# A change to a kernel

A Trainium2 kernel in Tile for eight cores. Each change is traced through the code before it is run; then its result is given, and at the end why.

## The inputs

From the reference program:

~~~python
D_MODEL = 2048
BATCH = 1
SEQ = 512
DEPTH = 1
MIX_WIDTH = D_MODEL
ATTN_WIDTH = MIX_WIDTH // 2
LRU_WIDTH = MIX_WIDTH - ATTN_WIDTH
HEAD_DIM = 128
N_ATTN_HEADS = ATTN_WIDTH // HEAD_DIM
N_LRU_BLOCKS = 8
LRU_BLOCK = LRU_WIDTH // N_LRU_BLOCKS
CONV_WIDTH = 4
LRU_C = 8.0
Q_BLOCK = 128
D_FF = -(-8 * D_MODEL // (3 * 256)) * 256
IN_WIDTH = 3 * ATTN_WIDTH + 2 * LRU_WIDTH
RMS_EPS = 1e-6
kernel_name = "hymba_stickbreak_rglru_swiglu_sandwich"
_drawn_inputs = setup_float32
def setup_float32(seed: int = 0) -> dict:
    key = jax.random.key(0)
    ks = jax.random.split(key, 20)
    f32 = jnp.float32
    def normal(k, shape, fan_in):
        return jax.random.normal(k, shape, f32) * (fan_in ** -0.5)
    def gain(k, shape):
        return 1.0 + 0.02 * jax.random.normal(k, shape, f32)
    def small(k, shape):
        return 0.01 * jax.random.normal(k, shape, f32)
    x = jax.random.normal(ks[0], (BATCH, SEQ, D_MODEL), f32)
    u = jax.random.uniform(ks[10], (DEPTH, LRU_WIDTH), f32, 0.9, 0.999)
    a0 = u ** (1.0 / LRU_C)
    lru_lambda = jnp.log(a0) - jnp.log1p(-a0)
    return {
        "x": x,
        "pre_mix_norm": gain(ks[1], (DEPTH, D_MODEL)),
        "post_mix_norm": gain(ks[2], (DEPTH, D_MODEL)),
        "pre_ffn_norm": gain(ks[3], (DEPTH, D_MODEL)),
        "post_ffn_norm": gain(ks[4], (DEPTH, D_MODEL)),
        "w_in": normal(ks[5], (DEPTH, D_MODEL, IN_WIDTH), D_MODEL),
        "conv_w": normal(ks[6], (DEPTH, CONV_WIDTH, LRU_WIDTH), CONV_WIDTH),
        "conv_b": small(ks[7], (DEPTH, LRU_WIDTH)),
        "w_rgate": normal(ks[8], (DEPTH, N_LRU_BLOCKS, LRU_BLOCK, LRU_BLOCK), LRU_BLOCK),
        "b_rgate": small(ks[9], (DEPTH, LRU_WIDTH)),
        "w_igate": normal(ks[11], (DEPTH, N_LRU_BLOCKS, LRU_BLOCK, LRU_BLOCK), LRU_BLOCK),
        "b_igate": small(ks[12], (DEPTH, LRU_WIDTH)),
        "lru_lambda": lru_lambda,
        "attn_out_norm": gain(ks[13], (DEPTH, ATTN_WIDTH)),
        "lru_out_norm": gain(ks[14], (DEPTH, LRU_WIDTH)),
        "w_out": normal(ks[15], (DEPTH, MIX_WIDTH, D_MODEL), MIX_WIDTH),
        "w_ffn_gate": normal(ks[16], (DEPTH, D_MODEL, D_FF), D_MODEL),
        "w_ffn_up": normal(ks[17], (DEPTH, D_MODEL, D_FF), D_MODEL),
        "w_ffn_down": normal(ks[18], (DEPTH, D_FF, D_MODEL), D_FF),
    }
def setup_float32(seed=0):
    import zlib
    import numpy as np
    out = dict(_drawn_inputs(seed))
    spreads = {}
    factors = {'post_mix_norm': 3.351,
     'pre_ffn_norm': 3.552,
     'post_ffn_norm': 17.421,
     'b_rgate': 26.828,
     'b_igate': 8.0,
     'attn_out_norm': 15.42,
     'lru_out_norm': 16.86}
    for name, (base, spread) in spreads.items():
        noise = np.random.default_rng([zlib.crc32(name.encode()), seed]).standard_normal(out[name].shape)
        drawn = base * np.exp(spread * noise) if base else spread * noise
        out[name] = __import__('jax').numpy.asarray(drawn.astype(out[name].dtype))
    for name, factor in factors.items():
        out[name] = (out[name] * factor).astype(out[name].dtype)
    return out
def setup_inputs():
    return {k: jnp.asarray(v).astype(jnp.bfloat16) for k, v in setup_float32(0).items()}
~~~

## The kernel

This version passes the check below. Parts that the changes do not touch are left out, as marked.

~~~python
import concourse.bass as bass
from concourse import mybir
from contextlib import ExitStack
BF = mybir.dt.bfloat16
F32 = mybir.dt.float32
I32 = mybir.dt.int32
ACT = mybir.ActivationFunctionType
ALU = mybir.AluOpType
AX = mybir.AxisListType.X
ALL = ("core_a", "core_b", "hbm")
GROUPS = [list(range(8))]
EPS = 1e-6
GELU_K = 0.7978845608028654
def input_shard_spec():
    return {
        "pre_ffn_norm": (None, ALL),
        "w_out": (None, None, ALL),
        "w_ffn_gate": (None, None, ALL),
        "w_ffn_up": (None, None, ALL),
        "w_ffn_down": (None, None, ALL),
        "conv_w": (None, None, ALL),
        "conv_b": (None, ALL),
# ... lines 23 to 32 left out
def kernel(tc, ins, outs):
# ... lines 34 to 37 left out
    V = nc.vector
    S = nc.scalar
    PE = nc.tensor
    SP = nc.sync
    def hold(later, earlier, why):
        tc.add_manual_dep(later.ins, earlier.ins.name,
                          mybir.DependencyInfo(mybir.DependencyClass.Sync, mybir.DependencyReason.DATA), reason=why)
    with ExitStack() as top:
        top.enter_context(tc.manual_schedule())
        P = top.enter_context(tc.sbuf_pool(name="perm", bufs=1))
        w_gu = P.tile([128, 16, 1472], BF, name="w_gu")
        XT = [P.tile([128, 8, 512], BF, name=f"XT{h}") for h in range(2)]
        x1m = P.tile([128, 4, 256], BF, name="x1m")
        xcol = P.tile([128, 4, 256], BF, name="xcol")
        YB = [P.tile([128, 4160], BF, name=f"Y{h}") for h in range(2)]
        Y = [t[:, 0:4096].rearrange("p (b r f) -> p b r f", b=2, r=8) for t in YB]
        M = [P.tile([128, 8, 512], BF, name=f"M{h}") for h in range(2)]
        MS = [P.tile([128, 8, 4], BF, name=f"MS{h}") for h in range(2)]
        MG = [P.tile([128, 8, 8], BF, name=f"MG{h}") for h in range(2)]
        YS = [P.tile([128, 8, 8], BF, name=f"YS{h}") for h in range(2)]
        mgd = P.tile([128, 4, 256], BF, name="mgd")
        g1bc = P.tile([128, 256], BF, name="g1bc")
        g3bc = P.tile([128, 256], BF, name="g3bc")
        vec = P.tile([128, 10], F32, name="vec")
        gown = P.tile([128, 6], F32, name="gown")
        ident = P.tile([128, 128], BF, name="ident")
        ones1 = P.tile([128, 1], BF, name="ones1")
        onesb = P.tile([128, 128], BF, name="onesb")
        sxx = P.tile([128, 4], F32, name="sxx")
        halfc = P.tile([128, 8], F32, name="halfc")
        epsc = P.tile([128, 1], F32, name="epsc")
        tiny = P.tile([128, 1], F32, name="tiny")
        lnhalf = P.tile([128, 1], F32, name="lnhalf")
        g12 = P.tile([128, 2], F32, name="g12")
        R1 = P.tile([128, 256], BF, name="R1")
        R2 = [P.tile([128, 256], F32, name=f"R2_{h}") for h in range(2)]
        r1 = [P.tile([128, 2], F32, name=f"r1_{h}") for h in range(2)]
        hmsg = P.tile([128, 5, 256], BF, name="hmsg0")
        hmix = [P.tile([64, 256], BF, name=f"hmix{h}") for h in range(2)]
        PS = top.enter_context(tc.psum_pool(name="ps", bufs=1))
        def acc(name, shape=(128, 256), dt=F32):
            return PS.tile(list(shape), dt, name=name, tag="acc", bufs=5)
        def tpb(name, shape, dt=BF):
            return PS.tile(list(shape), dt, name=name, tag="tp", bufs=3)
        ph1 = ExitStack()
        A = ph1.enter_context(tc.sbuf_pool(name="phaseA", bufs=1))
        w_out_sb = [A.tile([128, 8, 256], BF, name=f"w_out{i}") for i in range(2)]
        wing = {n: A.tile([128, 16, 128], BF, name=f"w_{n}") for n in "xgqkv"}
        gidx = {"q": 0, "k": 1, "v": 2, "x": 3, "g": 4}
        xg = [A.tile([128, 8, 516], BF, name=f"xg{h}") for h in range(2)]
        msgX = [A.tile([128, 516], BF, name=f"msgX{h}") for h in range(2)]
        Rbc = A.tile([128, 512], F32, name="Rbc")
        negones = A.tile([128, 128], BF, name="negones")
        Ltri = A.tile([128, 128], BF, name="Ltri")
        zeros = A.tile([128, 128], BF, name="zeros")
        maskT = A.tile([128, 128], BF, name="maskT")
        rcol = A.tile([128, 4], F32, name="rcol")
        hb = A.tile([128, 2], F32, name="hb")
        la = A.tile([128, 4], F32, name="la")
        c4 = A.tile([128, 2], F32, name="c4")
        dcw = A.tile([128, 4, 128], BF, name="dcw")
        wr = A.tile([128, 128], BF, name="wr")
        wi = A.tile([128, 128], BF, name="wi")
        rowA = [A.tile([2 + 2 * i, 128], BF, name=f"rowA{i}") for i in range(2)]
        rowG = A.tile([16, 128], BF, name="rowG")
        gmix = A.tile([128, 16], F32, name="gmix")
        sq0 = A.tile([128, 2, 4], F32, name="sq0")
        xf = w_gu[:].rearrange("p k f -> p (k f)")[:, 16 * 1472 - 4096:16 * 1472].rearrange("p (t f) -> p t f", t=2)
        xj = w_gu[:].rearrange("p k f -> p (k f)")[:, 16 * 1472 - 6144:16 * 1472 - 4096].rearrange("p (t c f) -> p t c f", t=2, c=2)
        rowB = A.tile([10, 128], BF, name="rowB")
        qT = A.tile([128, 512], BF, name="qT")
        kT = A.tile([128, 512], BF, name="kT")
        vt = A.tile([128, 4, 128], BF, name="vt")
        xl = A.tile([128, 3 + 512], BF, name="xl")
        ph0 = ExitStack()
        cc = ph0.enter_context(tc.collective(replica_groups=GROUPS, shared_outs=[t[:] for t in (*xg, *XT, *Y, *YS, *M, *MS, *MG)], sems=16))
        sX, sY, sM, sF = cc.sems[0:2], cc.sems[2:4], cc.sems[4:6], cc.sems[6:8]
        sS, sZ, sL = cc.sems[8:10], cc.sems[10:12], cc.sems[12:14]
        sG = cc.sems[14:16]
        def load_x(eng, pid, h):
            eng.dma_start(out=xcol[:, 2 * h:2 * h + 2, :], in_=x[0, h * 256:(h + 1) * 256, bass.ds(pid * 256, 256)].rearrange("(t p) f -> p t f", p=128))
        def load_xf(c):
            SP.dma_start(out=xf[:, :, c * 512:(c + 1) * 512], in_=x[0, 0:256, c * 512:(c + 1) * 512].rearrange("(t p) f -> p t f", p=128))
        load_xf(0)
        pid_a = S.partition_id()
        SP.dma_start(out=rowG[:], in_=ins["pre_mix_norm"][0, :].rearrange("(k p) -> k p", p=128))
        for c in range(1, 4):
            load_xf(c)
        load_x(S, pid_a, 1)
        S.dma_start(out=rowA[0][:], in_=ins["pre_mix_norm"][0, bass.ds(pid_a * 256, 256)].rearrange("(k p) -> k p", p=128))
        for k0 in (0, 8):
            S.dma_start(out=wing["x"][:, k0:k0 + 8, :], in_=ins["w_in"][0, k0 * 128:k0 * 128 + 1024, bass.ds(pid_a * 128 + gidx["x"] * 1024, 128)]
                        .rearrange("(k p) f -> p k f", p=128))
        pid_s = SP.partition_id()
        SP.dma_start(out=rowA[1][0:2, :], in_=ins["pre_ffn_norm"][0, :].rearrange("(k p) -> k p", p=128))
        SP.dma_start(out=rowA[1][2:4, :], in_=ins["post_mix_norm"][0, :].rearrange("(k p) -> k p", p=128))
        S.preload_act_table_set("natural_log_exp_and_others")
        V.memset(onesb[:], 1.0)
        V.memset(negones[:], -1.0)
        V.memset(zeros[:], 0.0)
        V.memset(lnhalf[:], -0.6931471805599453)
        V.memset(halfc[:], -0.5)
        V.memset(epsc[:], EPS)
        V.memset(tiny[:], 1e-19)
        V.memset(ones1[:], 1.0)
        V.memset(xl[:, 0:3], 0.0)
        g.affine_select(out=ident[:], in_=onesb[:], pattern=[[-1, 128]], compare_op=ALU.is_equal,
                        fill=0.0, base=0, channel_multiplier=1)
        g.affine_select(out=Ltri[:], in_=negones[:], pattern=[[-1, 128]], compare_op=ALU.is_gt,
                        fill=0.0, base=0, channel_multiplier=1)
        g.affine_select(out=maskT[:], in_=zeros[:], pattern=[[1, 128]], compare_op=ALU.is_gt,
                        fill=-1e30, base=0, channel_multiplier=-1)
        g.dma_start(out=rowB[0:4, :], in_=ins["conv_w"][0, :, :])
        for i, n in ((7, "lru_lambda"), (8, "attn_out_norm"), (9, "lru_out_norm"), (4, "conv_b"), (5, "b_rgate"), (6, "b_igate")):
            g.dma_start(out=rowB[i:i + 1, :], in_=ins[n][0:1, :])
        T = ph1.enter_context(tc.sbuf_pool(name="temps", bufs=1))
        def load_w(n, after=None, k0=0, k1=16):
            d = SP.dma_start(out=wing[n][:, k0:k1, :], in_=ins["w_in"][0, k0 * 128:k1 * 128, bass.ds(pid_s * 128 + gidx[n] * 1024, 128)]
                             .rearrange("(k p) f -> p k f", p=128))
            for a in after or ():
                hold(d, a, "load behind an exchange")
        def load_wo(i, after=None, k0=0, k1=8):
            d = SP.dma_start(out=w_out_sb[i][:, k0:k1, :], in_=ins["w_out"][0, i * 1024 + k0 * 128:i * 1024 + k1 * 128, :].rearrange("(k p) f -> p k f", p=128))
            for a in after or ():
                hold(d, a, "load behind an exchange")
        pieces = [("w_ffn_gate", 0, 320, 0), ("w_ffn_up", 256, 512, 320), ("w_ffn_up", 0, 256, 576),
                  ("w_ffn_gate", 320, 704, 832), ("w_ffn_up", 448, 704, 1216)]
        def load_gu(p, k0, k1, after=None):
            n, a, b, o = pieces[p]
            d = SP.dma_start(out=w_gu[:, k0:k1, o:o + b - a],
                             in_=ins[n][0, k0 * 128:k1 * 128, a:b].rearrange("(k p) f -> p k f", p=128))
            if after is not None:
                hold(d, after, "load behind an exchange")
# ... lines 171 to 176 left out
        def hs(h):
            return slice(h * 256, (h + 1) * 256)
        def rsqrt_pool(dst, src, n):
            g.tensor_tensor(out=dst, in0=src, in1=halfc[:, 0:n], op=ALU.pow)
        def rows_to_cols(row, n, dst):
            ps = tpb("rows", (128, n))
            PE.transpose(ps[:], row[0:n, :], ident[0:n, 0:n])
            V.tensor_copy(dst[:, 0:n], ps[:])
        def conv_weights():
            for k in range(4):
                (V if k % 2 == 0 else g).tensor_scalar(out=dcw[:, k, :], in0=ident[:], scalar1=cw[:, k:k + 1], scalar2=None, op0=ALU.mult)
        def small_vectors(part):
            if part == 0:
                S.activation(out=la[:, 0:1], in_=lam, func=ACT.Abs)
                S.activation(out=la[:, 1:2], in_=la[:, 0:1], func=ACT.Exp, scale=-1.0)
                S.activation(out=la[:, 2:3], in_=la[:, 1:2], func=ACT.Ln, bias=1.0)
                return
            V.tensor_scalar(out=hb[:], in0=vec[:, 5:7], scalar1=0.5, scalar2=None, op0=ALU.mult)
            V.scalar_tensor_tensor(out=la[:, 3:4], in0=lam, scalar=0.0, in1=la[:, 2:3], op0=ALU.min, op1=ALU.subtract)
            V.tensor_scalar(out=c4[:, 0:1], in0=la[:, 3:4], scalar1=4.0, scalar2=None, op0=ALU.mult)
            V.tensor_scalar(out=c4[:, 1:2], in0=la[:, 3:4], scalar1=8.0, scalar2=None, op0=ALU.mult)
            V.tensor_tensor(out=g12[:], in0=gown[:, 4:6], in1=g2own, op=ALU.mult)
        def x_squares(h, eng):
            for t in range(2):
                jx = ltile("junk", BF, bufs=3)
                acc_ = msgX[h][:, 512 + 2 * t:514 + 2 * t].bitcast(F32)
                xv = xcol[:, 2 * h + t, :]
                if eng[t] == "a":
                    S.activation(out=jx[:], in_=xv, func=ACT.Square, accum_out=acc_)
                else:
                    V.scalar_tensor_tensor(out=jx[:], in0=xv, scalar=1.0, in1=xv, op0=ALU.mult, op1=ALU.mult, accum_out=acc_)
        def warm(n):
            wp = tpb("warm", (128, 512), F32)
            for _ in range(n):
                PE.matmul(wp[:], onesb[:], onesb[:].unsqueeze(1).to_broadcast([128, 4, 128]), start=True, stop=True)
        xtp = {}
        def x_transpose(h):
            if h == 0:
                xt0 = tpb("xt0", (128, 512))
            for j in range(2):
                xtp[h, j] = acc(f"xtp{h}{j}", (128, 256), BF) if h else xt0[:, j * 256:(j + 1) * 256]
                for t in range(2):
                    PE.transpose(xtp[h, j][:, t * 128:(t + 1) * 128], xcol[:, 2 * h + t, j * 128:(j + 1) * 128], ident[:])
        def x_chunk(c):
            ps = acc(f"xf{c}", (128, 4, 256), BF)
            for k in range(4):
                for t in range(2):
                    PE.transpose(ps[:, k, t * 128:(t + 1) * 128], xf[:, t, (4 * c + k) * 128:(4 * c + k + 1) * 128], ident[:])
            return ps
        def x_evac(c, ps):
            for k in range(4):
                kt = 4 * c + k
                o = xg[0][:, kt // 2, (kt % 2) * 256:(kt % 2) * 256 + 256]
                if k % 2 == 0:
                    V.tensor_scalar(out=o, in0=ps[:, k, :], scalar1=gmix[:, kt:kt + 1], scalar2=None, op0=ALU.mult)
                else:
                    S.activation(out=o, in_=ps[:, k, :], func=ACT.Copy, scale=gmix[:, kt:kt + 1])
        def x_sq(c):
            for t in range(2):
                jx = xj[:, t, c % 2, :]
                xv = xf[:, t, c * 512:(c + 1) * 512]
                if t == 0:
                    V.scalar_tensor_tensor(out=jx, in0=xv, scalar=1.0, in1=xv, op0=ALU.mult, op1=ALU.mult, accum_out=sq0[:, t, c:c + 1])
                else:
                    S.activation(out=jx, in_=xv, func=ACT.Square, accum_out=sq0[:, t, c:c + 1])
        def x_send(h):
            a = S.activation(out=msgX[h][:, 256:512], in_=xtp[h, 1][:], func=ACT.Copy, scale=gown[:, 1:2])
            d = V.tensor_scalar(out=msgX[h][:, 0:256], in0=xtp[h, 0][:], scalar1=gown[:, 0:1], scalar2=None, op0=ALU.mult)
            cc.remote_dma_broadcast_einops(xg[h][:].bitcast(I32), msgX[h][:].bitcast(I32), remote_sem=sX[h], repeat="R p f -> S p R f")
            return a, d
        def x_ffn(h):
            for j in range(2):
                V.tensor_scalar(out=msgM[h][:].rearrange("p (t j f) -> p j t f", t=2, j=2)[:, j], in0=xtp[h, j][:].rearrange("p (t f) -> p t f", t=2), scalar1=gown[:, 2 + j:3 + j], scalar2=None, op0=ALU.mult)
        def x_ffn_send(h):
            cc.remote_dma_broadcast_einops(XT[h][:].bitcast(I32), msgM[h][:].bitcast(I32), remote_sem=sF[h], repeat="R p f -> S p R f")
        dgx = {}
        def row_scale(h, part):
            c = slice(2 * h, 2 * h + 2)
            if part == 0:
                V.tensor_reduce(out=sxx[:, c], in_=xg[h][:, :, 512:516].bitcast(F32).rearrange("p r f -> p f r") if h else sq0[:], axis=AX, op=ALU.add)
                if h == 0:
                    S.activation(out=rcol[:, c], in_=sxx[:, c], func=ACT.Ln, scale=1.0 / 2048, bias=epsc[:])
                    S.activation(out=rcol[:, c], in_=rcol[:, c], func=ACT.Exp, scale=-0.5)
                else:
                    V.tensor_scalar(out=rcol[:, c], in0=sxx[:, c], scalar1=1.0 / 2048, scalar2=EPS, op0=ALU.mult, op1=ALU.add)
                    g.tensor_tensor(out=rcol[:, c], in0=rcol[:, c], in1=halfc[:, 0:2], op=ALU.pow)
            elif part == 1:
                dgx[h] = T.tile([128, 2, 128], BF, name="dgx")
                for t in range(2):
                    V.tensor_scalar(out=dgx[h][:, t, :], in0=ident[:], scalar1=rcol[:, 2 * h + t:2 * h + t + 1], scalar2=None, op0=ALU.mult)
            else:
                psr = tpb("psr", (128, 256), F32)
                PE.matmul(psr[:], onesb[:], dgx[h][:].rearrange("p t f -> p (t f)"), start=True, stop=True)
                V.tensor_copy(Rbc[:, hs(h)], psr[:])
        def project(n, h, ps=None, k0=0, k1=16, order=tuple(range(16))):
            if ps is None:
                ps = acc(f"p{n}{h}")
            for i in range(k0, k1):
                kt = order[i]
                PE.matmul(ps[:], wing[n][:, kt, :], xg[h][:, kt // 2, (kt % 2) * 256:(kt % 2) * 256 + 256], start=i == 0, stop=i == 15)
            return ps
        def evac_x(h, ps):
            V.tensor_tensor(out=xl[:, 3 + h * 256:3 + (h + 1) * 256], in0=ps[:], in1=Rbc[:, hs(h)], op=ALU.mult)
        def evac_q(h, ps):
            V.scalar_tensor_tensor(out=qT[:, hs(h)], in0=ps[:], scalar=128.0 ** -0.5, in1=Rbc[:, hs(h)], op0=ALU.mult, op1=ALU.mult)
        def evac_k(h, ps):
            V.tensor_tensor(out=kT[:, hs(h)], in0=ps[:], in1=Rbc[:, hs(h)], op=ALU.mult)
        def project_v(ps, h, t, k0=0, k1=16):
            for kt in range(k0, k1):
                PE.matmul(ps, xg[h][:, kt // 2, (kt % 2) * 256 + t * 128:(kt % 2) * 256 + (t + 1) * 128], wing["v"][:, kt, :], start=kt == 0, stop=kt == 15)
        def evac_v(ps, h, t, act=False):
            if act:
                S.activation(out=vt[:, 2 * h + t, :], in_=ps, func=ACT.Copy, scale=rcol[:, 2 * h + t:2 * h + t + 1])
                return
            V.tensor_scalar(out=vt[:, 2 * h + t, :], in0=ps, scalar1=rcol[:, 2 * h + t:2 * h + t + 1], scalar2=None, op0=ALU.mult)
        def ltile(name, dt=F32, bufs=1):
            return T.tile([128, 256], dt, name=name, tag=name, bufs=bufs)
        def conv(h):
            ps = acc("conv")
            for k in range(4):
                PE.matmul(ps[:], dcw[:, k, :], xl[:, k + h * 256:k + h * 256 + 256], start=k == 0, stop=k == 3)
            return ps
        def conv_out(ps):
            xc = ltile("xc", BF, bufs=2)
            V.tensor_scalar(out=xc[:], in0=ps[:], scalar1=convb, scalar2=None, op0=ALU.add)
            return xc
        def gates_mm(xc, gr=None, gi=None):
            if gr is None:
                gr, gi = acc("gr"), acc("gi")
            PE.matmul(gr[:], wr[:], xc[:], start=True, stop=True)
            PE.matmul(gi[:], wi[:], xc[:], start=True, stop=True)
            return gr, gi
        def gates_act(gr, gi, xc):
            tr, ti, av, th, a2 = ltile("tr"), ltile("ti"), ltile("av"), ltile("th"), ltile("a2")
            S.activation(out=tr[:], in_=gr[:], func=ACT.Tanh, scale=0.5, bias=hb[:, 0:1])
            S.activation(out=ti[:], in_=gi[:], func=ACT.Tanh, scale=0.5, bias=hb[:, 1:2])
            S.activation(out=a2[:], in_=tr[:], func=ACT.Exp, scale=c4[:, 1:2], bias=c4[:, 1:2])
            S.activation(out=th[:], in_=tr[:], func=ACT.Tanh, scale=c4[:, 0:1], bias=c4[:, 0:1])
            S.activation(out=av[:], in_=tr[:], func=ACT.Exp, scale=c4[:, 0:1], bias=c4[:, 0:1])
            return av, th, ti, a2
        def gates_v(th, ti, a2, xc):
            V.scalar_tensor_tensor(out=th[:], in0=a2[:], scalar=1.0, in1=th[:], op0=ALU.add, op1=ALU.mult)
            V.scalar_tensor_tensor(out=ti[:], in0=ti[:], scalar=1.0, in1=xc[:], op0=ALU.add, op1=ALU.mult)
        def gelu_in(h, ps, gl, g3):
            V.tensor_tensor(out=gl[:], in0=ps[:], in1=Rbc[:, hs(h)], op=ALU.mult)
            S.activation(out=g3[:], in_=gl[:], func=ACT.Square)
        def gelu_u(gl, g3):
            V.scalar_tensor_tensor(out=g3[:], in0=g3[:], scalar=1.0 / 0.044715, in1=gl[:], op0=ALU.add, op1=ALU.mult)
            V.tensor_scalar(out=g3[:], in0=g3[:], scalar1=-80.0 / (2 * 0.044715 * GELU_K), scalar2=None, op0=ALU.max)
        def gelu_act(gl, g3):
            S.activation(out=g3[:], in_=g3[:], func=ACT.Exp, scale=-2.0 * 0.044715 * GELU_K)
            S.activation(out=g3[:], in_=g3[:], func=ACT.Ln, bias=1.0)
            S.activation(out=g3[:], in_=g3[:], func=ACT.Exp, scale=-1.0)
        hst = {}
        def scan_act(th):
            S.activation(out=th[:], in_=th[:], func=ACT.Ln, scale=-1.0, bias=tiny[:])
            S.activation(out=th[:], in_=th[:], func=ACT.Exp, scale=0.5, bias=lnhalf[:])
        def scan_b(th, ti):
            g.tensor_tensor(out=ti[:], in0=ti[:], in1=th[:], op=ALU.mult)
        def scan_v(h, av, ti):
            hst[h] = ltile("hst", bufs=2)
            V.tensor_tensor_scan(out=hst[h][:], data0=av[:], data1=ti[:], initial=0.0 if h == 0 else hst[0][:, 255:256],
                                 op0=ALU.mult, op1=ALU.add)
        def lru_out(h, gl):
            yl = ltile("yl", bufs=2)
            V.tensor_tensor(out=yl[:], in0=hst[h][:], in1=gl[:], op=ALU.mult)
            return yl
# ... lines 344 to 347 left out
        NCOL = [[384], [512, 384]]
        def scores(h, b):
            z = tpb(f"z{h}{b}", (128, 512), F32)
            for kb, q0, q1, c0 in lay[h][b]:
                diag = q0 == kb * 128
                PE.matmul(z[:, c0:c0 + q1 - q0], kT[:, kb * 128:(kb + 1) * 128], qT[:, q0:q1], start=True, stop=not diag)
                if diag:
                    PE.matmul(z[:, c0:c0 + 128], ident[:], maskT[:], start=False, stop=True)
            return z
        def softplus(h, b, z, pool):
            n = NCOL[h][b]
            az = pool.tile([128, n], F32, name=f"az{h}{b}")
            S.activation(out=az[:], in_=z[:, 0:n], func=ACT.Abs)
            S.activation(out=az[:], in_=az[:], func=ACT.Exp, scale=-1.0)
            S.activation(out=az[:], in_=az[:], func=ACT.Ln, bias=1.0)
            return az
        def logs(h, b, z, az, pool):
            n = NCOL[h][b]
            sp = pool.tile([128, n], BF, name=f"sp{h}{b}")
            lb = pool.tile([128, n], F32, name=f"lb{h}{b}")
            V.scalar_tensor_tensor(out=sp[:], in0=z[:, 0:n], scalar=0.0, in1=az[:], op0=ALU.max, op1=ALU.add)
            def log_beta():
                V.scalar_tensor_tensor(out=lb[:], in0=z[:, 0:n], scalar=0.0, in1=az[:], op0=ALU.min, op1=ALU.subtract)
                return lb
            return sp, log_beta
        def suffix(h, b, sps):
            s = tpb(f"s{h}{b}", (128, 512), F32)
            flat = [(bb, e) for bb in range(len(lay[h])) for e in lay[h][bb]]
            for kb, q0, q1, c0 in lay[h][b]:
                later = [(bb, e) for bb, e in flat if e[0] > kb]
                PE.matmul(s[:, c0:c0 + q1 - q0], Ltri[:], sps[b][:, c0:c0 + q1 - q0], start=True, stop=not later)
                for j, (bb, (jb, p0, p1, d0)) in enumerate(later):
                    PE.matmul(s[:, c0 + p0 - q0:c0 + q1 - q0], negones[:], sps[bb][:, d0:d0 + p1 - p0],
                              start=False, stop=j == len(later) - 1)
            return s
        def weights(h, b, s, lb, pool):
            n = NCOL[h][b]
            W = pool.tile([128, n], BF, name=f"W{h}{b}")
            V.tensor_tensor(out=lb[:], in0=s[:, 0:n], in1=lb[:], op=ALU.add)
            S.activation(out=W[:], in_=lb[:], func=ACT.Exp)
            return W
        def attn_out(h, Ws):
            yps = tpb(f"y{h}", (128, 256), F32)
            flat = [(b, e) for b in range(len(lay[h])) for e in lay[h][b]]
            for i, (b, (kb, q0, q1, c0)) in enumerate(flat):
                PE.matmul(yps[:, q0 - h * 256:q1 - h * 256], vt[:, kb, :], Ws[b][:, c0:c0 + q1 - q0],
                          start=i == 0, stop=i == len(flat) - 1)
            return yps
        msgY = [T.tile([128, 512], BF, name=f"msgY{h}") for h in range(2)]
        msgZ = [T.tile([128, 8], BF, name=f"msgZ{h}") for h in range(2)]
        msgM = [T.tile([128, 512], BF, name=f"msgM{h}") for h in range(2)]
        msgS = [T.tile([128, 12], BF, name=f"msgS{h}") for h in range(2)]
        sqt = {}
        def lru_msg(h, yl, gl, g3):
            sqt[h] = T.tile([128, 2, 256], BF, name="sq", bufs=2)
            d = V.scalar_tensor_tensor(out=msgY[h][:, 256:512], in0=yl[:], scalar=glr, in1=g3[:], op0=ALU.mult, op1=ALU.mult)
            cc.remote_dma_broadcast_einops(Y[h][:, 1].bitcast(I32), msgY[h][:, 256:512].bitcast(I32), remote_sem=sL[h], repeat="R p f -> S p R f")
            return d
        def lru_squares(h, yl, gl, g3):
            g.tensor_tensor(out=gl[:], in0=yl[:], in1=g3[:], op=ALU.mult)
            S.activation(out=sqt[h][:, 1, :], in_=gl[:], func=ACT.Square)
        def attn_msg(h, yps):
            d = V.tensor_scalar(out=msgY[h][:, 0:256], in0=yps[:], scalar1=gat, scalar2=None, op0=ALU.mult)
            q = S.activation(out=sqt[h][:, 0, :], in_=yps[:], func=ACT.Square)
            cc.remote_dma_broadcast_einops(Y[h][:, 0].bitcast(I32), msgY[h][:, 0:256].bitcast(I32), remote_sem=sY[h], repeat="R p f -> S p R f")
            return q
        def attn_sums(h):
            sps = tpb("sps", (128, 4), F32)
            for t in range(2):
                for br in (1, 0):
                    PE.matmul(sps[:, 2 * t + br:2 * t + br + 1], sqt[h][:, br, t * 128:(t + 1) * 128], ones1[:], start=True, stop=True)
            d = V.tensor_copy(msgZ[h][:].bitcast(F32), sps[:])
            cc.remote_dma_broadcast_einops(YS[h][:].bitcast(I32), msgZ[h][:].bitcast(I32), remote_sem=sZ[h], repeat="R p f -> S p R f")
            return d
        def branch_rstd(h):
            st = T.tile([128, 4], F32, name="st", bufs=2)
            r = V.tensor_reduce(out=st[:], in_=YS[h][:].bitcast(F32).rearrange("p r f -> p f r"), axis=AX, op=ALU.add)
            V.tensor_scalar(out=st[:], in0=st[:], scalar1=1.0 / 1024, scalar2=EPS, op0=ALU.mult, op1=ALU.add)
            g.tensor_tensor(out=st[:], in0=st[:], in1=halfc[:, 0:4], op=ALU.pow)
            return st, r
        def mix_mm(h, t, br, mps, k0=0, k1=8):
            for r in range(k0, k1):
                PE.matmul(mps[:, br * 256:(br + 1) * 256], Y[h][:, br, r, t * 128:(t + 1) * 128], w_out_sb[br][:, r, :], start=r == 0, stop=r == 7)
        ms_ = {}
        def mix_rows(h, t, mps, st):
            ma = ltile("ma", bufs=2)
            S.activation(out=ma[:], in_=mps[:, 0:256], func=ACT.Copy, scale=st[:, 2 * t:2 * t + 1])
            m = ltile("m", BF, bufs=2)
            V.scalar_tensor_tensor(out=m[:], in0=mps[:, 256:512], scalar=st[:, 2 * t + 1:2 * t + 2], in1=ma[:], op0=ALU.mult, op1=ALU.add)
            ms_[t] = m
        def stats_m(h):
            mst = msgS[h][:].bitcast(F32)
            for t in range(2):
                j1 = ltile("junk", BF, bufs=3)
                S.activation(out=j1[:], in_=ms_[t][:], func=ACT.Square, accum_out=mst[:, t:t + 1])
            cc.remote_dma_broadcast_einops(MS[h][:].bitcast(I32), msgS[h][:, 0:4].bitcast(I32), remote_sem=sS[h], repeat="R p f -> S p R f")
        def stats_g(h, parts=(0, 1)):
            mst = msgS[h][:].bitcast(F32)
            def cross(t):
                j3 = ltile("junk", BF, bufs=3)
                return V.scalar_tensor_tensor(out=j3[:], in0=mgd[:, 2 * h + t, :], scalar=1.0, in1=xcol[:, 2 * h + t, :], op0=ALU.mult,
                                              op1=ALU.mult, accum_out=mst[:, 2 + t:3 + t])
            if 0 in parts:
                for t in range(2):
                    mg = mgd[:, 2 * h + t, :]
                    (V if t == 0 else g).tensor_tensor(out=mg, in0=ms_[t][:], in1=g1bc[:], op=ALU.mult)
                    j2 = ltile("junk", BF, bufs=3)
                    S.activation(out=j2[:], in_=mg, func=ACT.Square, accum_out=mst[:, 4 + t:5 + t])
                cross(0)
            if 1 in parts:
# ... lines 458 to 460 left out
        def mix_send(h, t):
            mtp = tpb("mtp", (128, 256))
            for j in range(2):
                PE.transpose(mtp[:, j * 128:(j + 1) * 128], ms_[t][:, j * 128:(j + 1) * 128], ident[:])
            for j in range(2):
                c = t * 256 + j * 128
                d = V.tensor_scalar(out=msgM[h][:, c:c + 128], in0=mtp[:, j * 128:(j + 1) * 128], scalar1=g12[:, j:j + 1], scalar2=None, op0=ALU.mult)
            c = slice(t * 256, (t + 1) * 256)
            cc.remote_dma_broadcast_einops(M[h][:, :, c].bitcast(I32), msgM[h][:, c].bitcast(I32), remote_sem=sM[h], repeat="R p f -> S p R f")
            return d
        s3t = {}
        def ffn_scale1(h):
            s3 = P.tile([128, 6], F32, name="s3", tag="s3", bufs=2)
            s3t[h] = s3
            first = V.tensor_reduce(out=s3[:, 0:2], in_=MS[h][:].bitcast(F32).rearrange("p r f -> p f r"), axis=AX, op=ALU.add)
            u = P.tile([128, 4], F32, name="u", tag="u", bufs=2)
            V.tensor_scalar(out=u[:, 0:2], in0=s3[:, 0:2], scalar1=1.0 / 2048, scalar2=EPS, op0=ALU.mult, op1=ALU.add)
            g.tensor_tensor(out=r1[h][:], in0=u[:, 0:2], in1=halfc[:, 0:2], op=ALU.pow)
            return first
        def ffn_scale1b(h):
            row_bcast(row_diag(r1[h]), R1)
        def row_diag(col):
            dg = P.tile([128, 2, 128], BF, name="dgb", tag="dgb", bufs=1)
            for t in range(2):
                V.tensor_scalar(out=dg[:, t, :], in0=ident[:], scalar1=col[:, t:t + 1], scalar2=None, op0=ALU.mult)
            return dg
        def row_bcast(dg, dst, act=False):
            rps = tpb("rps", (128, 256), F32)
            PE.matmul(rps[:], onesb[:], dg[:].rearrange("p t f -> p (t f)"), start=True, stop=True)
            if act:
                S.copy(dst[:], rps[:])
            else:
                V.tensor_copy(dst[:], rps[:])
        def combine(h, eng, *parts):
            views = []
            for r, js in parts:
                mv = M[h][:, r, :].rearrange("p (t j f) -> p t j f", t=2, j=2)[:, :, js, :]
                xv = XT[h][:, r, :].rearrange("p (t j f) -> p t j f", t=2, j=2)[:, :, js, :]
                views.append((mv, xv, js.stop - js.start))
            for mv, xv, n in views:
                eng.tensor_tensor(out=mv, in0=mv, in1=R1[:].rearrange("p (t f) -> p t f", t=2).unsqueeze(2).to_broadcast([128, 2, n, 128]), op=ALU.mult)
            for mv, xv, n in views:
                d = eng.tensor_tensor(out=mv, in0=mv, in1=xv, op=ALU.add)
            return d
        def x1_own(h):
            for t in range(2):
                V.scalar_tensor_tensor(out=x1m[:, 2 * h + t, :], in0=mgd[:, 2 * h + t, :], scalar=r1[h][:, t:t + 1],
                                       in1=xcol[:, 2 * h + t, :], op0=ALU.mult, op1=ALU.add)
        def ffn_scale2(h):
# ... lines 510 to 512 left out
            u = P.tile([128, 4], F32, name="u", tag="u", bufs=2)
# ... lines 514 to 522 left out
            return u
        def gcol(i):
            return 128 * i if i < 2 else 832 + 128 * (i - 2)
        def ucol(i):
            return 576 + 128 * i if i < 2 else (320 + 64 if i == 2 else 1216 + 128 * (i - 3))
        MIX = 256
        J2 = slice(0, 2)
        def gu_group(h, cols, names, k0=0, k1=16, ps=None):
            if ps is None:
                ps = [acc(f"{n}{h}") for n in names]
            for kt in range(k0, k1):
                for p_, c in zip(ps, cols):
                    PE.matmul(p_[:], w_gu[:, kt, c:c + 128], M[h][:, kt // 2, :].rearrange("p (t j f) -> p j t f", t=2, j=2)[:, kt % 2], start=kt == 0, stop=kt == 15)
            return ps
        def swiglu(h, gp, up, dst, lo=0, n=128):
            gs = P.tile([128, 256], F32, name="gs", tag="gs", bufs=2)
            us = P.tile([128, 256], BF, name="us", tag="us", bufs=2)
            V.tensor_tensor(out=gs[:n, :], in0=gp, in1=R2[h][0:n, :], op=ALU.mult)
            S.activation(out=gs[:n, :], in_=gs[:n, :], func=ACT.Silu)
            V.tensor_tensor(out=us[:n, :], in0=up, in1=R2[h][lo:lo + n, :], op=ALU.mult)
            return g.tensor_tensor(out=dst, in0=gs[:n, :], in1=us[:n, :], op=ALU.mult)
        ps = x_chunk(0)
        rows_to_cols(rowG, 16, gmix)
        x_evac(0, ps)
        x_sq(0)
        warm(2)
        ps1 = x_chunk(1)
        x_evac(1, ps1)
        warm(2)
        x_sq(1)
        ps2 = x_chunk(2)
        x_evac(2, ps2)
        x_transpose(1)
        rows_to_cols(rowA[0], 2, gown[:, 0:2])
        x_squares(1, "va")
        sent_x1 = x_send(1)
        x_sq(2)
        warm(2)
        d_wr = SP.dma_start(out=wr[:], in_=ins["w_rgate"][0, 0, :, :])
        SP.dma_start(out=wi[:], in_=ins["w_igate"][0, 0, :, :])
        for a in sent_x1:
            hold(d_wr, a, "load behind an exchange")
        load_w("q", None, 0, 8)
        load_w("q", None, 8, 16)
        for n in "gkv":
            for k0 in (0, 8):
                load_w(n, None, k0, k0 + 8)
        load_wo(1)
        load_wo(0, None, 0, 4)
        SP.dma_start(out=g1bc[:], in_=ins["post_mix_norm"][0:1, :].to_broadcast([128, 256]))
        load_x(SP, pid_s, 0)
        ps3 = x_chunk(3)
        x_evac(3, ps3)
        x_sq(3)
        row_scale(0, 0)
        row_scale(0, 1)
        px = project("x", 0, None, 0, 7)
        rows_to_cols(rowB, 10, vec)
        small_vectors(0)
        rows_to_cols(rowA[1], 4, gown[:, 2:6])
        x_ffn(1)
        project("x", 0, px, 7, 11)
        S.preload_act_table_set("exp_and_others")
        conv_weights()
        row_scale(0, 2)
        project("x", 0, px, 11, 16)
        evac_x(0, px)
        small_vectors(1)
        cv = conv(0)
        cc.wait_inc(sX[1], 16, acquire=[xg[1][:]])
        row_scale(1, 0)
        xc = conv_out(cv)
        px = project("x", 1, None, 0, 6)
        gr, gi = gates_mm(xc)
        gl0, g30 = ltile("gl"), ltile("g3")
        av, th, ti, a2 = gates_act(gr, gi, xc)
        S.preload_act_table_set("natural_log_exp_and_others")
        project("x", 1, px, 6, 13)
        row_scale(1, 1)
# ... lines 602 to 623 left out
        load_gu(0, 0, 4)
        pv = [acc(f"pv0{t}", (128, 128)) for t in range(2)]
        project("q", 1, pq, 8, 12)
        z = scores(0, 0)
# ... lines 628 to 640 left out
        evac_q(1, pq)
        gr, gi = acc("gr"), acc("gi")
        mp0, mp1 = acc("m00", (128, 512)), acc("m01", (128, 512))
        pk = project("k", 1, None, 0, 10)
        x_transpose(0)
        x_ffn(0)
        yps = attn_out(0, [W0])
        attn_msg(0, yps)
        S.preload_act_table_set("exp_and_others")
        gates_mm(xc1, gr, gi)
        cc.wait_inc(sL[0], 16, acquire=[Y[0][:, 1]])
# ... lines 652 to 654 left out
        load_gu(2, 0, 4, after=sums0)
# ... lines 656 to 672 left out
        evac_k(1, pk)
        S.preload_act_table_set("natural_log_exp_and_others")
        project("g", 1, pg, 1, 7)
        sent_m0 = mix_send(0, 1)
# ... lines 677 to 681 left out
        load_gu(0, 4, 8, after=sent_m0)
        later_gu = []
        for k0 in (8, 12):
            for p in (0, 2):
                later_gu.append((p, k0, k0 + 4))
        for k0 in (0, 8):
            for p in (1, 3):
                later_gu.append((p, k0, k0 + 8))
        for p, k0, k1 in later_gu[0:2]:
            load_gu(p, k0, k1)
# ... lines 692 to 698 left out
        gelu_in(1, pg, gl1, g31)
        pv = acc("pv1", (128, 2, 128))
        project_v(pv[:, 0, :], 1, 0)
        row_bcast(dg1, R1)
# ... lines 703 to 709 left out
        for i, (p, k0, k1) in enumerate(later_gu[2:]):
            load_gu(p, k0, k1, after=early if i == 0 else None)
        for t in range(2):
            evac_v(pv[:, t, :], 1, t, act=True)
# ... lines 714 to 732 left out
        gu_group(0, quad[0:2], ("g", "u"), 12, 16, quad_ps[0:2])
        S.preload_act_table_set("silu_and_others")
        scan_v(1, av, ti)
        swiglu(0, quad_ps[0][:], quad_ps[1][:], hmsg[:, 0, :])
# ... lines 737 to 745 left out
        load_gu(4, 0, 8, after=sums1)
# ... lines 747 to 756 left out
        st1, _ = branch_rstd(1)
        mps = [acc(f"m1{t}", (128, 512)) for t in range(2)]
        for br in (1, 0):
            mix_mm(1, 0, br, mps[0])
# ... lines 761 to 790 left out
        B = top.enter_context(tc.sbuf_pool(name="ffn", bufs=1, reuse_waits="tile"))
        H = [B.tile([128, 5, 8, 256], BF, name=f"H{h}") for h in range(2)]
        Hm = [B.tile([128, 4, 256], BF, name=f"Hm{h}") for h in range(2)]
        X1 = [B.tile([128, 8, 2, 256], BF, name=f"X1_{h}") for h in range(2)]
        w_d = B.tile([128, 8, 5, 256], BF, name="w_d")
        w_dm = B.tile([128, 4, 256], BF, name="w_dm")
        Ff = [YB[0][:], YB[1][:]]
        F = [Ff[t // 2][:, (t % 2) * 2080:(t % 2) * 2080 + 2064].rearrange("p (r f) -> p r f", r=8) for t in range(3)]
        F3 = [Ff[1][:, 2080 + c * 1024:2080 + (c + 1) * 1024].rearrange("p (r f) -> p r f", r=8) for c in range(2)]
        FS = Ff[1][:, 4128:4160].rearrange("p (r f) -> p r f", r=8)
        hmsgs = [hmsg, B.tile([128, 5, 256], BF, name="hmsg1")]
# ... lines 802 to 809 left out
        with tc.collective(replica_groups=GROUPS, shared_outs=[t[:] for t in (*H, *Hm, *X1, *YB)], sems=9) as c2:
            sems = list(c2.sems)
            s_h, s_x = sems[0:2], sems[2]
            def send_h(h, tiles):
                for q in tiles:
                    c2.remote_dma_broadcast_einops(H[h][:, q, :, :], hmsgs[h][:, q, :], remote_sem=s_h[h], repeat="R p f -> S p R f")
            def send_mix(h):
                c2.remote_dma_broadcast_einops(Hm[h][:], hmix[h][:], remote_sem=s_h[h], repeat="R (a p) f -> S (R p) a f", sizes={"a": 4})
            def send_x1(h):
                c2.remote_dma_broadcast_einops(X1[h][:].rearrange("p r t f -> p r (t f)"), x1m[:, 2 * h:2 * h + 2, :].rearrange("p t f -> p (t f)"),
                                               remote_sem=s_x, repeat="R p f -> S p R f")
# ... lines 821 to 823 left out
            for i in range(5):
                if i == 0:
# ... lines 826 to 828 left out
                    send_mix(1)
                else:
                    gp, up = gu_group(1, (gcol(i), ucol(i)), ("g", "u"))
                swiglu(1, gp[:], up[:], hmsgs[1][:, i, :])
# ... lines 833 to 839 left out
            def down(t, c0=0, c1=256):
                h, tt = t // 2, t % 2
                tsl = slice(tt * 128, (tt + 1) * 128)
                dps = acc("dps", (128, c1 - c0))
                for a in range(4):
                    PE.matmul(dps[:], Hm[h][:, a, tsl], w_dm[:, a, c0:c1], start=a == 0, stop=False)
                for i in range(5):
                    for r in range(8):
                        PE.matmul(dps[:], H[h][:, i, r, tsl], w_d[:, r, i, c0:c1], start=False, stop=(i == 4 and r == 7))
                return dps
            def down_send(t, dps):
                fm = B.tile([128, 258], BF, name="fm", bufs=2)
                jf = B.tile([128, 256], BF, name="jf", bufs=2)
                S.activation(out=jf[:], in_=dps[:], func=ACT.Square, accum_out=fm[:, 256:258].bitcast(F32))
                V.tensor_tensor(out=fm[:, 0:256], in0=dps[:], in1=g3bc[:], op=ALU.mult)
                c2.remote_dma_broadcast_einops(F[t].bitcast(I32), fm[:].bitcast(I32), remote_sem=sems[3 + t], repeat="R p f -> S p R f")
                c2.wait_inc(sems[3 + t], 16, acquire=[F[t]])
            def rms_rows(fs, parts):
                first = V.tensor_reduce(out=fs[:, 0:1], in_=parts, axis=AX, op=ALU.add)
                S.activation(out=fs[:, 1:2], in_=fs[:, 0:1], func=ACT.Ln, scale=1.0 / 2048, bias=epsc[:])
                S.activation(out=fs[:, 1:2], in_=fs[:, 1:2], func=ACT.Exp, scale=-0.5)
                return first
            outs2 = []
            def finish_rows(t):
                h, tt = t // 2, t % 2
                fs = B.tile([128, 2], F32, name="fs", bufs=2)
# ... lines 866 to 877 left out
            fm3 = B.tile([128, 256], BF, name="fm3")
            fst = B.tile([128, 4], BF, name="fst")
            def last_send(c, dps, sm):
                jf = B.tile([128, 256], BF, name="jf", bufs=2)
                S.activation(out=jf[:, 0:128], in_=dps[:], func=ACT.Square, accum_out=fst[:, 2 * c:2 * c + 2].bitcast(F32))
                if c == 1:
                    c2.remote_dma_broadcast_einops(FS.bitcast(I32), fst[:].bitcast(I32), remote_sem=sm[2], repeat="R p f -> S p R f")
                d = V.tensor_tensor(out=fm3[:, c * 128:(c + 1) * 128], in0=dps[:], in1=g3bc[:, c * 128:(c + 1) * 128], op=ALU.mult)
                c2.remote_dma_broadcast_einops(F3[c].bitcast(I32), fm3[:, c * 128:(c + 1) * 128].bitcast(I32), remote_sem=sm[c], repeat="R p f -> S p R f")
                if c == 1:
                    hold(outs2[-2], d, "store behind the last exchange")
            def finish_last(sm):
                ov = out[0, 384:512, :].rearrange("p (r f) -> p r f", r=8)
                fs = B.tile([128, 2], F32, name="fs", bufs=2)
# ... lines 892 to 902 left out
                def add(eng, rs, cs):
                    eng.tensor_tensor(out=X1[1][:, rs, 1, cs], in0=fr[:, rs, cs], in1=X1[1][:, rs, 1, cs], op=ALU.add)
# ... lines 905 to 929 left out
~~~

## The check

Each version is built for the chip and then run in the instruction-level simulator with its race detector on. The run must end, and the outputs must be finite and agree with the reference within bounds. A version can fail by a data race, a semaphore race, a deadlock, NaN or inf, wrong values, a read of memory that it has not written, or a refusal by the build. The simulator fills memory that was never written with NaN and refuses most reads of bytes that still belong to an earlier tile. Tile gives a tile its slot at its first write; tiles of one tag take their slots in the order in which the code first writes them, while other ready work may be reordered; a deadlock over slots is found when the kernel is built.

## Change 1, to the kernel above

~~~diff
--- before.py
+++ after.py
@@ -103,7 +103,8 @@
         gmix = A.tile([128, 16], F32, name="gmix")
         sq0 = A.tile([128, 2, 4], F32, name="sq0")
         xf = w_gu[:].rearrange("p k f -> p (k f)")[:, 16 * 1472 - 4096:16 * 1472].rearrange("p (t f) -> p t f", t=2)
-        xj = w_gu[:].rearrange("p k f -> p (k f)")[:, 16 * 1472 - 6144:16 * 1472 - 4096].rearrange("p (t c f) -> p t c f", t=2, c=2)
+        xj = w_gu[:].rearrange("p k f -> p (k f)")[:, 16 * 1472 - 6144:16 * 1472 - 4096].rearrange("p (e f) -> p e f", e=4)
+        xr = xj[:, 3]
         rowB = A.tile([10, 128], BF, name="rowB")
         qT = A.tile([128, 512], BF, name="qT")
         kT = A.tile([128, 512], BF, name="kT")
@@ -118,6 +119,7 @@
             eng.dma_start(out=xcol[:, 2 * h:2 * h + 2, :], in_=x[0, h * 256:(h + 1) * 256, bass.ds(pid * 256, 256)].rearrange("(t p) f -> p t f", p=128))
         def load_xf(c):
             SP.dma_start(out=xf[:, :, c * 512:(c + 1) * 512], in_=x[0, 0:256, c * 512:(c + 1) * 512].rearrange("(t p) f -> p t f", p=128))
+        S.preload_act_table_set("natural_log_exp_and_others")
         load_xf(0)
         pid_a = S.partition_id()
         SP.dma_start(out=rowG[:], in_=ins["pre_mix_norm"][0, :].rearrange("(k p) -> k p", p=128))
@@ -131,7 +133,6 @@
         pid_s = SP.partition_id()
         SP.dma_start(out=rowA[1][0:2, :], in_=ins["pre_ffn_norm"][0, :].rearrange("(k p) -> k p", p=128))
         SP.dma_start(out=rowA[1][2:4, :], in_=ins["post_mix_norm"][0, :].rearrange("(k p) -> k p", p=128))
-        S.preload_act_table_set("natural_log_exp_and_others")
         V.memset(onesb[:], 1.0)
         V.memset(negones[:], -1.0)
         V.memset(zeros[:], 0.0)
@@ -218,31 +219,42 @@
                 for t in range(2):
                     PE.transpose(xtp[h, j][:, t * 128:(t + 1) * 128], xcol[:, 2 * h + t, j * 128:(j + 1) * 128], ident[:])
         def x_chunk(c):
-            ps = acc(f"xf{c}", (128, 4, 256), BF)
-            for k in range(4):
-                for t in range(2):
-                    PE.transpose(ps[:, k, t * 128:(t + 1) * 128], xf[:, t, (4 * c + k) * 128:(4 * c + k + 1) * 128], ident[:])
-            return ps
-        def x_evac(c, ps):
-            for k in range(4):
-                kt = 4 * c + k
-                o = xg[0][:, kt // 2, (kt % 2) * 256:(kt % 2) * 256 + 256]
-                if k % 2 == 0:
-                    V.tensor_scalar(out=o, in0=ps[:, k, :], scalar1=gmix[:, kt:kt + 1], scalar2=None, op0=ALU.mult)
-                else:
-                    S.activation(out=o, in_=ps[:, k, :], func=ACT.Copy, scale=gmix[:, kt:kt + 1])
+            pss = []
+            for i in range(2):
+                ps = acc(f"xf{c}{i}", (128, 2, 256), BF)
+                for k in range(2):
+                    kt = 4 * c + 2 * i + k
+                    for t in range(2):
+                        PE.transpose(ps[:, k, t * 128:(t + 1) * 128], xf[:, t, kt * 128:(kt + 1) * 128], ident[:])
+                pss.append(ps)
+            return pss
+        def x_evac(c, pss):
+            for k in range(2):
+                for i in range(2):
+                    kt = 4 * c + 2 * i + k
+                    o = xg[0][:, kt // 2, (kt % 2) * 256:(kt % 2) * 256 + 256]
+                    if i == 0:
+                        V.tensor_scalar(out=o, in0=pss[i][:, k, :], scalar1=gmix[:, kt:kt + 1], scalar2=None, op0=ALU.mult)
+                    else:
+                        S.activation(out=o, in_=pss[i][:, k, :], func=ACT.Copy, scale=gmix[:, kt:kt + 1])
+        sq_eng = {(0, 0): "g", (1, 0): "g", (2, 0): "v", (3, 0): "v", (2, 1): "v", (0, 1): "a", (1, 1): "a", (3, 1): "a"}
         def x_sq(c):
             for t in range(2):
-                jx = xj[:, t, c % 2, :]
                 xv = xf[:, t, c * 512:(c + 1) * 512]
-                if t == 0:
-                    V.scalar_tensor_tensor(out=jx, in0=xv, scalar=1.0, in1=xv, op0=ALU.mult, op1=ALU.mult, accum_out=sq0[:, t, c:c + 1])
+                e = sq_eng[c, t]
+                if e == "a":
+                    S.activation(out=xj[:, 0], in_=xv, func=ACT.Square, accum_out=sq0[:, t, c:c + 1])
                 else:
-                    S.activation(out=jx, in_=xv, func=ACT.Square, accum_out=sq0[:, t, c:c + 1])
+                    en, jx = (V, xj[:, 1]) if e == "v" else (g, xj[:, 2])
+                    en.scalar_tensor_tensor(out=jx, in0=xv, scalar=1.0, in1=xv, op0=ALU.mult, op1=ALU.mult, accum_out=sq0[:, t, c:c + 1])
         def x_send(h):
             a = S.activation(out=msgX[h][:, 256:512], in_=xtp[h, 1][:], func=ACT.Copy, scale=gown[:, 1:2])
             d = V.tensor_scalar(out=msgX[h][:, 0:256], in0=xtp[h, 0][:], scalar1=gown[:, 0:1], scalar2=None, op0=ALU.mult)
             cc.remote_dma_broadcast_einops(xg[h][:].bitcast(I32), msgX[h][:].bitcast(I32), remote_sem=sX[h], repeat="R p f -> S p R f")
+            S.activation(out=xr[:, 256:512], in_=xtp[h, 1][:], func=ACT.Copy)
+            V.tensor_copy(xr[:, 0:256], xtp[h, 0][:])
+            for j in range(2):
+                xtp[h, j] = xr[:, j * 256:(j + 1) * 256]
             return a, d
         def x_ffn(h):
             for j in range(2):
@@ -541,23 +553,21 @@
             S.activation(out=gs[:n, :], in_=gs[:n, :], func=ACT.Silu)
             V.tensor_tensor(out=us[:n, :], in0=up, in1=R2[h][lo:lo + n, :], op=ALU.mult)
             return g.tensor_tensor(out=dst, in0=gs[:n, :], in1=us[:n, :], op=ALU.mult)
-        ps = x_chunk(0)
+        ps0 = x_chunk(0)
         rows_to_cols(rowG, 16, gmix)
-        x_evac(0, ps)
-        x_sq(0)
-        warm(2)
+        x_evac(0, ps0)
+        warm(1)
         ps1 = x_chunk(1)
         x_evac(1, ps1)
-        warm(2)
-        x_sq(1)
-        ps2 = x_chunk(2)
-        x_evac(2, ps2)
         x_transpose(1)
         rows_to_cols(rowA[0], 2, gown[:, 0:2])
         x_squares(1, "va")
         sent_x1 = x_send(1)
-        x_sq(2)
         warm(2)
+        ps2 = x_chunk(2)
+        x_evac(2, ps2)
+        x_sq(0)
+        x_sq(1)
         d_wr = SP.dma_start(out=wr[:], in_=ins["w_rgate"][0, 0, :, :])
         SP.dma_start(out=wi[:], in_=ins["w_igate"][0, 0, :, :])
         for a in sent_x1:
@@ -573,6 +583,7 @@
         load_x(SP, pid_s, 0)
         ps3 = x_chunk(3)
         x_evac(3, ps3)
+        x_sq(2)
         x_sq(3)
         row_scale(0, 0)
         row_scale(0, 1)
~~~

### Trace

1. The diff in order.
 - `xj`: the same 2048 columns of `w_gu`, recut from (t=2, c=2, 512) to (e=4, 512). `xr = xj[:, 3]` is new.
 - `S.preload_act_table_set("natural_log_exp_and_others")` moves to the front of the S stream.
 - `x_chunk`: two `acc` tiles (128, 2, 256) BF per chunk instead of one (128, 4, 256).
 - `x_evac`: V takes tile 0, S takes tile 1.
 - `x_sq`: engine from `sq_eng` (g, V or S), junk slot per engine, accumulators in `sq0`.
 - `x_send`: copies `xtp` from PSUM to `xr` and rebinds `xtp[h, j]` to views of `xr`.
 - Main order: `x_transpose(1)`/`x_send(1)` move ahead of chunk 2, `x_sq` calls move later, `warm` counts change.

2. `xj` bytes. The slice starts at 23552 - 6144 = 17408 and ends at 19456, which is 2048 columns = 4 × 512. `xf` starts at 19456. Slots: 0 at 17408, 1 at 17920, 2 at 18432, 3 (`xr`) at 18944..19456. There is no overlap with `xf`, and SBUF does not grow. `xj[:, 0]` is [128, 512], the shape of `xv`.

3. Could a weight load overwrite `xr` before `x_ffn(1)` reads it? `xr` covers row k=12 from offset 1280 (12 × 1472 = 17664) and row k=13 offsets 0..320. The writers there are piece 4 (`load_gu(4, 0, 8, ...)` covers k 0..7 only; its later half is not printed) and piece 0 with k 12..16, issued from `later_gu`. The printed loads come in the code well after `x_ffn(1)`, which sits just before `project("x", 0, px, 7, 11)`. Both go through the one tile `w_gu`, so Tile records the write-after-read on those bytes and puts a wait on the DMA. Ordered.

4. Who writes `xr` under that name before the read? `S.activation(out=xr[:, 256:512], in_=xtp[h, 1][:], func=ACT.Copy)` and `V.tensor_copy(xr[:, 0:256], xtp[h, 0][:])` fill all 512 columns. Then `xtp[h, j] = xr[:, j * 256:(j + 1) * 256]`, and `x_ffn(1)` reads `xtp[1, j][:]` as "p (t f)" with 256 columns. The rebind comes after both copies and after the two message writes, which still read PSUM. bf16 to bf16 copies keep the value, so `msgM[1]` gets the same product as before. For h=0, `x_transpose(0)` binds its own `xt0` views, and `x_send` is printed only for h=1. Values unchanged.

5. `x_chunk` indices. For c=0: i=0 gives kt 0, 1; i=1 gives kt 2, 3. For c=2: 8, 9 and 10, 11. For c=3: 12, 13 and 14, 15. Each tile is 2 × 256 × 2 B = 1 KiB, padded to a bank. A 128-wide bf16 transpose is contiguous, even in length and starts at a multiple of 256 B, so each element lands at its own address by the Trainium skill's PSUM page.

6. `x_evac` uses the same formula for kt, so c=0 writes V: 0, 1 and S: 2, 3; c=3 writes V: 12, 13 and S: 14, 15. All sixteen slices of `xg[0]` columns 0..512 per r are filled, each with `gmix[:, kt]`, written by `rows_to_cols(rowG, 16, gmix)` ahead of `x_evac(0, ps0)`. V and S now read different banks, which removes a pair that previously had to be serialized.

7. Do five `acc` slots suffice? First writes in order: xf00 s0, xf01 s1, xf10 s2, xf11 s3, xtp10 s4, xtp11 needs one back. The evacuation of chunk 0 frees s0 and s1; it needs only the chunk 0 transposes, `gmix` and nothing later on PE. Then xf20 takes another freed slot and xf21 needs one more, from `x_evac(1, ps1)`, which precedes it on V and S. xf30 and xf31 follow on slots released by `x_send(1)` or `x_evac(2, ps2)`. The last readers of `xtp1*` are now the `xr` copies, where formerly `x_ffn(1)` held both slots past `px`. Every release precedes, in its own stream, any work that depends on the waiting tile.
 The `xr` copies wait on `xtp`, and the message writes wait on `gown` from `rows_to_cols(rowA[0], 2, gown[:, 0:2])`; that needs a `tp` slot, the third of three after `rows` and `warm`. No cycle forms.

8. `x_sq` coverage. The keys of `sq_eng` are (0,0) g, (1,0) g, (2,0) V, (3,0) V, (2,1) V, (0,1) S, (1,1) S, (3,1) S: eight entries, all of c 0..3 × t 0..1. `sq0[:, t, c:c + 1]` is written once each. All four `x_sq` calls precede `row_scale(0, 0)`, whose `V.tensor_reduce` reads `sq0[:]`. Three engines now write it, and the reduce takes Tile's waits on g and S. Nothing unwritten is read.

9. Junk slots: S writes only slot 0, V slot 1, g slot 2. Repeated writes are by one engine on the same partitions, and nothing reads them. On g, core k serves the same sixteen partitions each time, so the warning about different Q7 cores does not bite. The old layout's junk sharing across c is gone.

10. Is `g.scalar_tensor_tensor(..., accum_out=...)` legal? The operands are SBUF only: `xf` bf16, `xj[:, 2]` bf16, `sq0` F32, so the PSUM ban on GpSimd does not apply. The accumulation is in F32. The Trainium skill describes accumulator outputs for VectorE and ScalarE and does not say whether GpSimd has one; for compute the printed kernel uses g for `tensor_tensor`, `tensor_scalar` and `affine_select` only. Refusal by the build remains possible here, and no printed line settles it. What is visible is that g gets only the two earliest pieces, with its own junk slot, a use consistent with a working slow engine.

11. The calls of `g` around it: before, `affine_select` and the `rowB` DMAs; after, `conv_weights`. Sharing the port pair with V delays but does not block for ever. The `affine_select` that makes `ident` still precedes.

12. Preload first on S: the later S functions before the "exp_and_others" switch are Copy, Square, Ln, Exp, Abs. The same functions ran with that set active before, and the move puts no activation ahead of it. `hold(d_wr, a, ...)` still receives the message instructions, since `a` and `d` are bound before the `xr` copies. The broadcast is recorded right after both message writes, with the same `sX[1]` and the same count of 16 in `cc.wait_inc`.

13. Weighing. Buffers, indices, slots, semaphores and values all trace through. The riskiest access to memory is the new read of `xr` inside `w_gu`, closed by the two copies in `x_send` and by `x_ffn(1)` preceding the loads. The one open point is the GpSimd accumulator of step 10, which would be a refusal by the build. The forecast is a pass, with that refusal as the main alternative.

Verdict before the run: it passes the check (chance of passing: 69 in 100).

### Result

The version was refused by the build.

~~~text
ValueError: I-294: Engine Pool is invalid for TensorScalarPtr instruction. Must be DVE. A scalar_tensor_tensor runs only on the Vector engine (DVE), and the compiler refuses the program. Use nc.vector.scalar_tensor_tensor
~~~

## Trying a fix

Step 10 left this refusal open. `sq_eng` sends (0, 0) and (1, 0) to g, so `x_sq` issues two `scalar_tensor_tensor` on Pool, a DVE-only instruction. Both squares can take a legal accumulating instruction; multiplying on g, if g does only that, would still leave both sums to another engine. No other printed line does this.

~~~diff
--- before.py
+++ after.py
@@ -238,5 +238,5 @@
                     else:
                         S.activation(out=o, in_=pss[i][:, k, :], func=ACT.Copy, scale=gmix[:, kt:kt + 1])
-        sq_eng = {(0, 0): "g", (1, 0): "g", (2, 0): "v", (3, 0): "v", (2, 1): "v", (0, 1): "a", (1, 1): "a", (3, 1): "a"}
+        sq_eng = {(0, 0): "v", (1, 0): "a", (2, 0): "v", (3, 0): "v", (2, 1): "v", (0, 1): "a", (1, 1): "a", (3, 1): "a"}
         def x_sq(c):
             for t in range(2):
@@ -246,6 +246,5 @@
                     S.activation(out=xj[:, 0], in_=xv, func=ACT.Square, accum_out=sq0[:, t, c:c + 1])
                 else:
-                    en, jx = (V, xj[:, 1]) if e == "v" else (g, xj[:, 2])
-                    en.scalar_tensor_tensor(out=jx, in0=xv, scalar=1.0, in1=xv, op0=ALU.mult, op1=ALU.mult, accum_out=sq0[:, t, c:c + 1])
+                    V.scalar_tensor_tensor(out=xj[:, 1], in0=xv, scalar=1.0, in1=xv, op0=ALU.mult, op1=ALU.mult, accum_out=sq0[:, t, c:c + 1])
         def x_send(h):
             a = S.activation(out=msgX[h][:, 256:512], in_=xtp[h, 1][:], func=ACT.Copy, scale=gown[:, 1:2])
~~~

All eight squares now use the two forms that the passing kernel already used, four on V and four on S. Each entry of `sq0` is still written once before the reduce, and each engine keeps its own junk slot; slot 2 falls idle. No tile or count is added. What remains is a fault that the build's refusal hid, in the new order of the `acc` slots or in `xr` inside `w_gu`; both trace through, so a pass is likely. Chance of passing: 88 in 100.

The patched version passed the check.

The patch cures the fault: the run confirms that this version builds and passes the check, though it was not run on a chip. It gives up the Pool share of the squares; `xj[:, 2]` stays unused, and the later squares, the split chunks and `xr` remain. The try's claim that multiplying on g "would still leave both sums to another engine" was tested by no run and rests on no printed line. The two hunks were only run together. The printed lines show no other place to mend.

## Why change 1 failed

The rule comes from the message: a `scalar_tensor_tensor` runs only on the Vector engine, and the build refuses it on Pool. It concerns the opcode and the engine, so the SBUF operands and the F32 accumulator do not help. Before the change `x_sq` had no Pool branch: t=0 went to V with this opcode, and t=1 went to S as an ACT.Square activation.

On a chip. The build refuses this version, so no program exists and nothing reaches a chip.

The trace in hindsight. Step 10 reached the deciding line, `en.scalar_tensor_tensor(...)` on g, but asked mainly whether GpSimd has an accumulator output. The opcode itself was the obstacle. It then called the placement "a use consistent with a working slow engine", which is no evidence of legality, and step 13 kept a pass on it.

The printed code gave a hint: every printed `scalar_tensor_tensor` call in the passing kernel is on V, while g is given `tensor_tensor`, `tensor_scalar` and `affine_select`. `stats_g` even alternates `(V if t == 0 else g)` for a `tensor_tensor` and keeps the following `scalar_tensor_tensor` on V. This is a hint, not proof; the rule itself is stated only by the message.

Step 9's reason on the Q7 cores, that each core serves the same sixteen partitions every time, holds but did not decide anything here. Its last sentence is false: in the failing version junk is still shared across c, since S writes `xj[:, 0]` for c = 0, 1 and 3, V writes `xj[:, 1]` for c = 2 and 3, and g is given `xj[:, 2]` for c = 0 and 1. That sharing is harmless: nothing reads the junk, and every write goes through the one tile `w_gu`, so Tile puts a wait between the repeated writes. Step 7 misplaces one release: the two tiles of chunk 0 and the two of chunk 1 free four slots, which serve xtp11, xf20, xf21 and xf30, so xf30 needs only `x_evac(1, ps1)`, and only xf31 needs a slot released by `x_send(1)` or `x_evac(2, ps2)`. This changes nothing in the outcome: the patched version keeps those tiles and their order, and it built and passed.

To carry over. When a change moves an instruction to another engine, check that the opcode itself is allowed there before its operands. A `scalar_tensor_tensor` on Pool is refused, even where `tensor_tensor` and `tensor_scalar` on Pool build.
